# Hybrid layer with gated delta-rule, differential and memory attention branches

A Trainium2 kernel in Tile, and a series of changes to it. Each change is traced through the code, then its result is given.

The kernel normalises `x`, splits it into high and low F32R parts in `hh` and `hl`, and runs most projections through `gemm`, which accumulates split products on TensorE into a two-bank `acc` tile. Python generators hold the side work of each head (decays, block inverses, chunk scans, attention), and each `tick` inside `gemm` advances every generator by one step, which fixes the order in which the code is written. Short products use one-bank PSUM tiles from `sd`; VectorE and ScalarE evacuate them, GpSimd helps to combine the results, and DRAM scratch tiles reshape the 32×32 blocks. Tile derives the semaphores and slot waits from the tile accesses. The three branches are gated and summed through `yscr`, then projected by `w_out`, normalised and added to `x`.

## The inputs

The reference program's inputs, by name, type and shape:

~~~text
x: float32 [1, 1024, 1024]
mem: float32 [1, 256, 1024]
pre_norm_w: float32 [1, 1024]
post_norm_w: float32 [1, 1024]
w_in: float32 [1, 1024, 13328]
gdn_conv_w: float32 [1, 4, 3072]
gdn_a_log: float32 [1, 8]
gdn_dt_bias: float32 [1, 8]
gdn_norm_w: float32 [1, 128]
diff_lambda: float32 [1, 4, 64]
diff_norm_w: float32 [1, 128]
mem_norm_w: float32 [1, 1024]
w_mem_kv: float32 [1, 1024, 2048]
w_br_gdn: float32 [1, 1024, 1024]
w_br_diff: float32 [1, 1024, 1024]
w_br_mem: float32 [1, 1024, 1024]
w_out: float32 [1, 1024, 1024]
~~~

## The kernel

This version passes the check below.

~~~python
import math
from contextlib import ExitStack
import concourse.bass as bass
import concourse.tile as tile
from concourse import mybir
from concourse.masks import make_identity
from concourse._compat import with_exitstack
F32 = mybir.dt.float32
F32R = mybir.dt.float32r
AF = mybir.ActivationFunctionType
ALU = mybir.AluOpType
PSUM = bass.MemoryType.PSUM
DRAM = bass.MemoryType.DRAM
P = 128
S = 1024
D = 1024
KT = D // P
NT = S // P
H = 8
MEM = 256
EPS = 1e-6
NEG = -1.0e30
LAM_INIT = 0.8 - 0.6 * math.exp(-0.3 * 0)
C_QKV = 0
C_AB = 3072
C_Z = 3088
C_DQ = C_Z + 1024
C_DK = C_DQ + 1024
C_DV = C_DK + 1024
C_DZ = C_DV + 1024
C_MQ = C_DZ + 1024
C_MZ = C_MQ + 1024
C_G = C_MZ + 1024
def bc(ap, n):
    return ap.unsqueeze(2).to_broadcast([ap.shape[0], ap.shape[1], n])
def bm(ap, m):
    return ap.unsqueeze(1).to_broadcast([ap.shape[0], m, ap.shape[1]])
@with_exitstack
def hybrid_layer_kernel(
    ctx: ExitStack,
    tc: tile.TileContext,
    x, mem, pre_w, post_w, w_in, conv_w, a_log, dt_bias, gdn_w, lam_v, diff_w,
    mem_w, w_kv, w_bg, w_bd, w_bm, w_out, out,
):
    nc = tc.nc
    x, mem, w_in, conv_w, lam_v, w_kv, w_bg, w_bd, w_bm, w_out, out = (
        t[0] for t in (x, mem, w_in, conv_w, lam_v, w_kv, w_bg, w_bd, w_bm, w_out, out)
    )
    def pool(name, bufs=1, space=None):
        kw = {} if space is None else {"space": space}
        return tc.tile_pool(name=name, bufs=bufs, **kw)
    cp = ctx.enter_context(pool("const"))
    hp = ctx.enter_context(pool("hp"))
    yp = ctx.enter_context(pool("yp"))
    op = ctx.enter_context(pool("op"))
    wp = ctx.enter_context(pool("wp"))
    sm = ctx.enter_context(pool("sm"))
    dp = ctx.enter_context(pool("dp", space=DRAM))
    accp = ctx.enter_context(pool("accp", space=PSUM))
    sidp = ctx.enter_context(pool("sidp", space=PSUM))
    uid = [0]
    def nm(s):
        uid[0] += 1
        return f"{s}_{uid[0]}"
    def ot(shape=(P, 8, P), dt=F32):
        return op.tile(list(shape), dt, name=nm("o"), tag="o", bufs=8)
    def qt(shape=(P, S), dt=F32):
        return op.tile(list(shape), dt, name=nm("q"), tag="q", bufs=8)
    def ht():
        return hp.tile([P, D], F32R, name=nm("h"), tag="h", bufs=16)
    def yt(shape=(P, S), dt=F32):
        return yp.tile(list(shape), dt, name=nm("y"), tag="y", bufs=8)
    def acc():
        return accp.tile([P, S], F32, name=nm("acc"), tag="acc", bufs=2)
    def sd():
        return sidp.tile([P, 4, P], F32, name=nm("sd"), tag="sd", bufs=4)
    def small(shape, tag, bufs=2, dt=F32):
        return sm.tile(list(shape), dt, name=nm(tag), tag=tag, bufs=bufs)
    def cst(shape, name, dt=F32):
        return cp.tile(list(shape), dt, name=name, tag=name)
    V, A, G, T = nc.vector, nc.scalar, nc.gpsimd, nc.tensor
    ident = cst([P, P], "ident")
    make_identity(nc, ident)
    tri = cst([P, P], "tri")
    G.memset(tri, 1.0)
    G.affine_select(tri, tri, pattern=[[1, P]], compare_op=ALU.is_ge, fill=0.0, base=0, channel_multiplier=-1)
    mneg = cst([P, P], "mneg")
    G.memset(mneg, 0.0)
    G.affine_select(mneg, mneg, pattern=[[1, P]], compare_op=ALU.is_ge, fill=NEG, base=0, channel_multiplier=-1)
    ones = cst([P, P], "ones")
    G.memset(ones, 1.0)
    mhalf = cst([P, 8], "mhalf")
    G.memset(mhalf, -0.5)
    phalf = cst([P, 8], "phalf")
    G.memset(phalf, 0.5)
    NR = 96 + 8 + 8 + 1 + 1
    xts = [ot((P, D)) for _ in range(NT)]
    for t in range(3):
        nc.sync.dma_start(xts[t], x[t * P:(t + 1) * P, :])
    rows = yt([NR, P])
    nc.sync.dma_start(rows[0:96, :], conv_w.rearrange("j (t p) -> (j t) p", p=P))
    nc.sync.dma_start(rows[96:104, :], pre_w.rearrange("o (t p) -> (o t) p", p=P))
    nc.sync.dma_start(rows[104:112, :], mem_w.rearrange("o (t p) -> (o t) p", p=P))
    nc.sync.dma_start(rows[112:113, :], gdn_w)
    nc.sync.dma_start(rows[113:114, :], diff_w)
    for t in range(3, NT):
        nc.sync.dma_start(xts[t], x[t * P:(t + 1) * P, :])
    cols = cst([P, NR], "cols")
    pr = sd()
    T.transpose(pr[:, 0, :NR], rows, ident[:NR, :NR])
    V.tensor_copy(cols, pr[:, 0, :NR])
    prew = cols[:, 96:104]
    memw = cols[:, 104:112]
    gdnw = cols[:, 112:113]
    dfw = cst([P, 1], "dfw")
    V.tensor_scalar(dfw, cols[:, 113:114], 1.0 - LAM_INIT, None, op0=ALU.mult)
    def rpow(out_, in_, mul, add, half):
        t = small([P, 8], "rp", 4)
        n = in_.shape[-1]
        V.tensor_scalar(t[:, :n], in_, mul, add, op0=ALU.mult, op1=ALU.add)
        G.tensor_tensor(out_, t[:, :n], half[:, :n], op=ALU.pow)
    def wsplit(src):
        shape = list(src.shape)
        raw = wp.tile(shape, F32, name=nm("wr"), tag="wr", bufs=3)
        nc.sync.dma_start(raw, src)
        hi = wp.tile(shape, F32R, name=nm("wh"), tag="wh", bufs=2)
        A.copy(hi, raw)
        lo = wp.tile(shape, F32R, name=nm("wl"), tag="wl", bufs=2)
        V.tensor_tensor(lo, raw, hi.bitcast(F32), op=ALU.subtract)
        return hi, lo
    def wcols(w, j, col, ncol=P):
        return w[j * 512:(j + 1) * 512, col:col + ncol].rearrange("(k p) c -> p k c", p=P)
    threads = []
    def spawn(gen):
        threads.append(gen)
    def tick():
        for g in list(threads):
            if next(g, threads) is threads:
                threads.remove(g)
    def until(cond):
        while not cond():
            tick()
    def flush():
        until(lambda: not threads)
    def pause(n):
        for _ in range(n):
            yield
    def late(n, gen):
        yield from pause(n)
        yield from gen
    def gemm(w, col, hh, hl):
        ps = acc()
        for j in range(2):
            hi, lo = wsplit(wcols(w, j, col))
            for kk in range(4):
                k = 4 * j + kk
                for f in range(2):
                    sl = slice(f * 512, f * 512 + 512)
                    T.matmul(ps[:, sl], lhsT=hi[:, kk], rhs=hh[k][:, sl], start=(k == 0), stop=False)
                    T.matmul(ps[:, sl], lhsT=hi[:, kk], rhs=hl[k][:, sl], start=False, stop=False)
                for f in range(2):
                    sl = slice(f * 512, f * 512 + 512)
                    T.matmul(ps[:, sl], lhsT=lo[:, kk], rhs=hh[k][:, sl], start=False, stop=(k == 7))
                tick()
        return ps
    hh = [ht() for _ in range(KT)]
    hl = [ht() for _ in range(KT)]
    for g4 in range(2):
        xs = []
        for t4 in range(4):
            t = 4 * g4 + t4
            xt = xts[t]
            ss = small([P, 1], "ss", 4)
            A.activation(qt((P, D)), xt, AF.Square, accum_out=ss)
            rs = small([P, 1], "rs", 4)
            rpow(rs, ss, 1.0 / D, EPS, mhalf)
            V.tensor_scalar(xt, xt, rs, None, op0=ALU.mult)
            xs.append(xt)
        for k in range(KT):
            pt = sd()
            for t4 in range(4):
                T.transpose(pt[:, t4], xs[t4][:, k * P:(k + 1) * P], ident)
            sl = slice(g4 * 512, g4 * 512 + 512)
            pf = pt.rearrange("p a b -> p (a b)")
            A.activation(hh[k][:, sl], pf, AF.Copy, scale=prew[:, k:k + 1])
            V.scalar_tensor_tensor(hl[k][:, sl], pf, prew[:, k:k + 1], hh[k][:, sl].bitcast(F32),
                                   op0=ALU.mult, op1=ALU.subtract)
    os = {}
    def channels(n, o, wcol):
        res = qt()
        for b in range(2):
            pt = sd()
            for c4 in range(4):
                T.transpose(pt[:, c4], o[:, 4 * b + c4], ident)
            A.activation(res[:, b * 512:(b + 1) * 512], pt.rearrange("p a b -> p (a b)"), AF.Copy, scale=wcol)
            if b == 0:
                yield
        os[n] = res
    yscr = dp.tile([KT, P, S], F32, name="yscr")
    yh, yl = [], []
    gts = {}
    def zmul(n, zcol, tile_):
        pz = gemm(w_in, zcol + n * P, hh, hl)
        sz = tile_()
        A.activation(sz, pz, AF.Silu)
        until(lambda: n in os)
        V.tensor_tensor(os[n], os[n], sz, op=ALU.mult)
    def gate(bi, n):
        pg = gemm(w_in, C_G + bi * D + n * P, hh, hl)
        gt = xtile()
        A.activation(gt, pg, AF.Sigmoid)
        gts[n] = gt
    def branch(bi, w_b, ahead, beside=None):
        oh, ol = [], []
        for n in range(KT):
            o = os.pop(n)
            hi = yt(dt=F32R)
            A.copy(hi, o)
            lo = ot((P, S), F32R)
            V.tensor_tensor(lo, o, hi.bitcast(F32), op=ALU.subtract)
            oh.append(hi)
            ol.append(lo)
        for n in range(KT):
            if n == 4 and beside:
                spawn(beside())
            for m in range(n + ahead + 1):
                if m < KT and m >= n and m not in gts:
                    gate(bi, m)
            if bi:
                yp_ = xtile()
                nc.sync.dma_start(yp_, yscr[n])
            pb = gemm(w_b, n * P, oh, ol)
            t = gts.pop(n)
            V.tensor_tensor(t, pb, t, op=ALU.mult)
            if bi:
                G.tensor_tensor(t, t, yp_, op=ALU.add)
            if bi < 2:
                nc.sync.dma_start(yscr[n], t)
            else:
                new = (lambda: qt((P, S), F32R)) if n < 4 else ht
                hi, lo = new(), new()
                A.copy(hi, t)
                V.tensor_tensor(lo, t, hi.bitcast(F32), op=ALU.subtract)
                yh.append(hi)
                yl.append(lo)
    with ExitStack() as gx:
        gp = gx.enter_context(pool("gp"))
        def vtile(shape=(P, S), dt=F32):
            return gp.tile(list(shape), dt, name=nm("v"), tag="v", bufs=4)
        def et(shape=(P, 512), dt=F32):
            return gp.tile(list(shape), dt, name=nm("e"), tag="e", bufs=3)
        wab = et((P, KT, 2, 16), F32R)
        raw = et((P, KT, 16))
        nc.sync.dma_start(raw, w_in[:, C_AB:C_AB + 16].rearrange("(k p) c -> p k c", p=P))
        A.copy(wab[:, :, 0], raw)
        V.tensor_tensor(wab[:, :, 1], raw, wab[:, :, 0].bitcast(F32), op=ALU.subtract)
        pab = acc()
        for k in range(KT):
            for f in range(2):
                sl = slice(f * 512, f * 512 + 512)
                w2 = wab[:, k].rearrange("p a b -> p (a b)")
                T.matmul(pab[:32, sl], lhsT=w2, rhs=hh[k][:, sl], start=(k == 0), stop=False)
                T.matmul(pab[:32, sl], lhsT=w2, rhs=hl[k][:, sl], start=False, stop=(k == 7))
        ab = gp.tile([P, NT, 16], F32, name="ab")
        hdt = cst([P, 2, 8], "hdt")
        nc.sync.dma_start(hdt[:, 0], a_log.to_broadcast([P, 8]))
        nc.sync.dma_start(hdt[:, 1], dt_bias.to_broadcast([P, 8]))
        nea = cst([P, 8], "nea")
        def hc(name):
            return gp.tile([P, 8, NT], F32, name=name)
        beta, negG, negeG, eGl, eLG = (hc(n) for n in ("beta", "negG", "negeG", "eGl", "eLG"))
        gscr = dp.tile([64, P], F32, name="gscr")
        ready = set()
        blk = tri.rearrange("p (a i) -> p a i", a=4)
        def decays():
            abT = vtile((32, S))
            A.copy(abT, pab[:32])
            yield
            pt = sd()
            pv = pt.rearrange("p a b -> p (a b)")[:, :256].rearrange("p (c e) -> p c e", e=32)
            for c in range(NT):
                T.transpose(pv[:, c], abT[:, c * P:(c + 1) * P], ident[:32, :32])
            ab0 = et((P, NT, 16))
            A.copy(ab0, pv[:, :, 0:16])
            V.tensor_tensor(ab, pv[:, :, 16:32], ab0, op=ALU.add)
            A.activation(nea, hdt[:, 0], AF.Exp)
            V.tensor_scalar(nea, nea, -1.0, None, op0=ALU.mult)
            yield
            scratch = et((P, 6, 8, NT))
            gg, xa, e, s, u, acc_s = (scratch[:, n] for n in range(6))
            aT = ab[:, :, 0:8].rearrange("p c h -> p h c")
            bT = ab[:, :, 8:16].rearrange("p c h -> p h c")
            A.activation(beta, bT, AF.Exp, scale=-1.0)
            V.tensor_scalar(beta, beta, 1.0, None, op0=ALU.add)
            V.reciprocal(beta, beta)
            V.tensor_tensor(xa, aT, bc(hdt[:, 1], NT), op=ALU.add)
            V.tensor_scalar(e, xa, -1.0, None, op0=ALU.mult)
            V.tensor_tensor(e, e, xa, op=ALU.min)
            A.activation(e, e, AF.Exp)
            V.tensor_scalar(u, e, 2.0, None, op0=ALU.add)
            V.reciprocal(u, u)
            V.tensor_tensor(s, e, u, op=ALU.mult)
            V.tensor_tensor(u, s, s, op=ALU.mult)
            V.tensor_scalar(acc_s, u, 1.0 / 19, 1.0 / 17, op0=ALU.mult, op1=ALU.add)
            for n in (15, 13, 11, 9, 7, 5, 3, 1):
                V.tensor_tensor(acc_s, acc_s, u, op=ALU.mult)
                V.tensor_scalar(acc_s, acc_s, 1.0 / n, None, op0=ALU.add)
            V.tensor_tensor(acc_s, acc_s, s, op=ALU.mult)
            V.tensor_scalar(xa, xa, 0.0, None, op0=ALU.max)
            V.tensor_scalar(acc_s, acc_s, 2.0, None, op0=ALU.mult)
            V.tensor_tensor(xa, xa, acc_s, op=ALU.add)
            V.tensor_tensor(gg, xa, bc(nea, NT), op=ALU.mult)
            gflat = gg.rearrange("p h c -> p (h c)")
            yield from pause(4)
            pg = sd()
            T.matmul(pg[:, 0, :64], lhsT=tri, rhs=gflat, start=True, stop=True)
            T.matmul(pg[:, 1, :64], lhsT=ones, rhs=gflat, start=True, stop=True)
            T.matmul(pg[:64, 2, :], lhsT=gflat, rhs=tri, start=True, stop=True)
            f64 = lambda t: t.rearrange("p h c -> p (h c)")
            V.tensor_scalar(f64(negG), pg[:, 0, :64], -1.0, None, op0=ALU.mult)
            A.activation(f64(negeG), pg[:, 0, :64], AF.Exp)
            A.activation(f64(eGl), pg[:, 1, :64], AF.Exp)
            V.tensor_scalar(negeG, negeG, -1.0, None, op0=ALU.mult)
            V.tensor_tensor(f64(eLG), pg[:, 1, :64], f64(negG), op=ALU.add)
            A.activation(eLG, eLG, AF.Exp)
            gT = et((64, P))
            A.copy(gT, pg[:64, 2, :])
            nc.sync.dma_start(gscr, gT)
            G.memset(tri, 1.0)
            G.affine_select(blk, blk, pattern=[[-32, 4], [0, 32]], compare_op=ALU.is_ge, fill=0.0, base=0,
                            channel_multiplier=1)
            G.affine_select(blk, blk, pattern=[[32, 4], [0, 32]], compare_op=ALU.is_ge, fill=0.0, base=31,
                            channel_multiplier=-1)
            ready.add("decays")
        spawn(decays())
        def conv_head(col, tile_):
            t = (col - C_QKV) // P
            ps = gemm(w_in, col, hh, hl)
            a = tile_((P, S))
            wj = lambda j: cols[:, j * 24 + t:j * 24 + t + 1]
            A.activation(a, ps, AF.Copy, scale=wj(3))
            for s_ in (1, 2, 3):
                V.scalar_tensor_tensor(a[:, s_:], ps[:, :S - s_], wj(3 - s_), a[:, s_:],
                                       op0=ALU.mult, op1=ALU.add)
            A.activation(a, a, AF.Silu)
            return a
        fj, nk = hc("fj"), hc("nk")
        lscr = [dp.tile([4, 4, 8, 32, 32], F32, name=nm("lscr")) for _ in range(2)]
        xscr = [dp.tile([2, 4, 4, 8, 32, 32], F32, name=nm("xscr")) for _ in range(2)]
        def transposed(src, b, ps):
            for c4 in range(4):
                c = 4 * b + c4
                T.transpose(ps[:, c4], src[:, c * P:(c + 1) * P], ident)
        def squares(src, ss):
            for b in range(2):
                ps = sd()
                transposed(src, b, ps)
                sq = et((P, 4, P))
                A.activation(sq, ps, AF.Square)
                V.tensor_reduce(ss[:, 4 * b:4 * b + 4], sq, axis=mybir.AxisListType.X, op=ALU.add)
                yield
        def decay(h, gm):
            nc.sync.dma_start(gm, gscr[8 * h:8 * h + 8, :].rearrange("c i -> (c i)").partition_broadcast(P))
            yield from pause(2)
            V.tensor_tensor(gm, gm, bm(mneg, 8), op=ALU.add)
            yield from pause(1)
            for c in range(8):
                A.activation(gm[:, c], gm[:, c], AF.Exp, bias=negG[:, h, c:c + 1])
        def chunk_products(b, dst, kT, rt, gm, diag=None):
            pl = sd()
            for c4 in range(4):
                cs = slice((4 * b + c4) * P, (4 * b + c4 + 1) * P)
                T.matmul(pl[:, c4], lhsT=kT[:, cs], rhs=rt[:, cs], start=True, stop=True)
            bs = slice(4 * b, 4 * b + 4)
            V.tensor_tensor(dst[:, bs], pl, gm[:, bs], op=ALU.mult)
            if diag is not None:
                for c4 in range(4):
                    c = 4 * b + c4
                    V.tensor_tensor_reduce(pl[:, c4], pl[:, c4], ident, 1.0, 0.0, op0=ALU.mult, op1=ALU.add,
                                           accum_out=diag[:, c:c + 1])
        kT, LTs, XT, vs, qs = {}, {}, {}, {}, {}
        pre = {}
        def key(h):
            kT[h] = conv_head(C_QKV + 1024 + h * P, yt)
            spawn(key_side(h))
        def key_side(h):
            while "decays" not in ready:
                yield
            yield from pause(3)
            L = LTs[h] = ot()
            yield from decay(h, L)
            ssk = small([P, 8], "ssk")
            for b in range(2):
                chunk_products(b, L, kT[h], kT[h], L, ssk)
                yield
            V.tensor_scalar(fj[:, h], ssk, EPS, None, op0=ALU.add)
            V.reciprocal(fj[:, h], fj[:, h])
            V.tensor_tensor(fj[:, h], fj[:, h], beta[:, h], op=ALU.mult)
            G.tensor_tensor(L, L, bc(fj[:, h], P), op=ALU.mult)
            rpow(nk[:, h], ssk, 1.0, EPS, phalf)
            yield
            for b in range(4):
                sl = slice(32 * b, 32 * b + 32)
                nc.sync.dma_start(lscr[h // 4][b, h % 4].rearrange("c j i -> j c i"), L[sl, :, sl])
            ready.add(("key", h))
        def inverses(g):
            while not all(("key", 4 * g + h4) in ready for h4 in range(4)):
                yield
            nb = qt((P, 32, 32))
            xb = qt((P, 32, 32))
            yield
            nc.sync.dma_start(nb, lscr[g].rearrange("b h c j i -> (b h c) j i"))
            G.memset(xb, 0.0)
            G.memset(xb.rearrange("p i c -> p (i c)")[:, 0:1024:33], 1.0)
            tmp = yt((P, 256))
            yield from pause(2)
            for j in range(31):
                m, n = 31 - j, j + 1
                tv = tmp[:, :m * n].rearrange("p (i c) -> p i c", c=n)
                V.tensor_tensor(tv, bc(nb[:, j, j + 1:32], n), bm(xb[:, j, 0:n], m), op=ALU.mult)
                V.tensor_tensor(xb[:, j + 1:32, 0:n], xb[:, j + 1:32, 0:n], tv, op=ALU.subtract)
                if 5 < j < 26 or j % 2:
                    yield
            V.tensor_copy(nb.rearrange("p c i -> p i c"), xb)
            yield
            nc.sync.dma_start(xscr[g][0].rearrange("b h c j i -> (b h c) j i"), nb)
            nc.sync.dma_start(xscr[g][1].rearrange("b h c j i -> (b h c) j i"), xb)
            yield
            for h4 in (0, 2):
                yield from combine(g, h4)
        def combine(g, h4):
            hs = (4 * g + h4, 4 * g + h4 + 1)
            Xd = yt((P, 2, 8, 64))
            G.memset(Xd, 0.0)
            for n, h in enumerate(hs):
                XT[h] = qt((P, 8, P))
                G.memset(XT[h], 0.0)
            yield
            for n, h in enumerate(hs):
                for b in range(4):
                    sl = slice(32 * b, 32 * b + 32)
                    nc.sync.dma_start(XT[h][sl, :, sl], xscr[g][0, b, h4 + n].rearrange("c j i -> j c i"))
                    if b < 3:
                        cs = slice(32 * (b % 2), 32 * (b % 2) + 32)
                        nc.sync.dma_start(Xd[sl, n, :, cs], xscr[g][1, b, h4 + n].rearrange("c i j -> i c j"))
            WX = et((P, 2, 2, 4, 32))
            Wd, Xs = WX[:, 0], WX[:, 1]
            for n in range(2):
                for p_ in range(2):
                    nc.sync.dma_start(Xs[:, n, 2 * p_:2 * p_ + 2],
                                      xscr[g][0, 2 * p_ + 1, h4 + n].rearrange("(q a) j i -> (a j) q i", a=4))
            XB = yt((P, 8, 4, 32))
            Lo = XB.rearrange("p g a i -> p (g a i)")[:, :512].rearrange("p (n c i) -> p n c i", n=2, c=8)
            for n, h in enumerate(hs):
                for p_ in range(2):
                    ks = slice(64 * p_, 64 * p_ + 32)
                    nc.sync.dma_start(Lo[ks, n], LTs[h][ks, :, 64 * p_ + 32:64 * p_ + 64])
            yield from pause(3)
            full = lambda p_: p_.rearrange("p a b -> p (a b)")
            Wb = et((P, 2, 2, P))
            pq = [(p_, q) for p_ in range(2) for q in range(2)]
            ws = [full(sd()).rearrange("p (n q i) -> p n q i", n=2, q=2) for _ in range(2)]
            for n in range(2):
                for q in range(2):
                    for p_, w in enumerate(ws):
                        ks, c4 = slice(64 * p_, 64 * p_ + 32), slice(4 * q, 4 * q + 4)
                        T.matmul(w[:, n, q], lhsT=Lo[ks, n, c4].rearrange("p c i -> p (c i)"), rhs=Xd[ks, n, c4, 0:32],
                                 start=True, stop=True)
            V.tensor_tensor(Wb.rearrange("p n q i -> p (n q) i"), ws[0].rearrange("p n q i -> p (n q) i"), bm(tri, 4),
                            op=ALU.mult)
            for p_, w in enumerate(ws):
                for a in range(4):
                    sl = slice(32 * a, 32 * a + 32)
                    A.copy(Wd[sl, :, 2 * p_:2 * p_ + 2], w[sl, :, :, sl])
            yield
            V.tensor_tensor(XB, Xs.rearrange("p n g i -> p (n g) i").unsqueeze(2).to_broadcast([P, 8, 4, 32]),
                            bm(tri, 8).rearrange("p m (a i) -> p m a i", a=4), op=ALU.mult)
            x0 = full(sd()).rearrange("p (n c i) -> p n c i", n=2, c=8)
            for n in range(2):
                for p_, q in pq:
                    c4, m = slice(4 * q, 4 * q + 4), 2 * p_ + q
                    if p_ == 0:
                        T.matmul(x0[32:64, n, c4], lhsT=Xs[:, n, m], rhs=Wb[:, n, q], start=True, stop=True)
                    T.matmul(x0[64 * p_:64 * p_ + 32, n, c4], lhsT=Wd[:, n, m],
                             rhs=XB[:, 4 * n + m].rearrange("p a i -> p (a i)"), start=True, stop=True)
            V.tensor_scalar(Xd[32:64, :, :, 0:32], x0[32:64], -1.0, None, op0=ALU.mult)
            for n, h in enumerate(hs):
                V.tensor_scalar(XT[h][0:32, :, 32:64], x0[0:32, n], -1.0, None, op0=ALU.mult)
                A.activation(XT[h][64:96, :, 96:128], x0[64:96, n], AF.Copy, scale=-1.0)
            yield
            W2 = XB.rearrange("p g a i -> p (g a i)").rearrange("p (n c i) -> p n c i", n=2, c=8)
            half = lambda p_: full(p_).rearrange("p (c i) -> p c i", c=8)
            for n, h in enumerate(hs):
                p2 = half(sd())
                for c in range(8):
                    T.matmul(p2[64:128, c], lhsT=LTs[h][0:64, c, 64:128], rhs=Xd[0:64, n, c], start=True, stop=True)
                A.copy(W2[64:128, n], p2[64:128])
            yield
            for n, h in enumerate(hs):
                p3 = half(sd())
                for c in range(8):
                    T.matmul(p3[0:64, c], lhsT=W2[64:128, n, c], rhs=XT[h][64:128, c, 64:128], start=True, stop=True)
                V.tensor_scalar(XT[h][0:64, :, 64:128], p3[0:64], -1.0, None, op0=ALU.mult)
            yield
            ready.update(("inv", h) for h in hs)
        def val(h):
            vs[h] = conv_head(C_QKV + 2048 + h * P, vtile)
            spawn(val_side(h))
        def val_side(h):
            yield from pause(5)
            v3 = vs[h].rearrange("p (c d) -> p c d", d=P)
            for b in range(2):
                pv_ = sd()
                transposed(vs[h], b, pv_)
                bs = slice(4 * b, 4 * b + 4)
                V.tensor_tensor(v3[:, bs], pv_, bc(nk[:, h, bs], P), op=ALU.mult)
                yield
            vs[h] = v3
            ready.add(("val", h))
        def qry(h):
            qs[h] = conv_head(C_QKV + h * P, ot)
            spawn(qry_side(h))
        def qry_side(h):
            AT = ot()
            yield from decay(h, AT)
            ssq = small([P, 8], "ssq", 4)
            yield from squares(qs[h], ssq)
            eg = [et() for _ in range(2)]
            for f in range(2):
                nc.sync.dma_start(eg[f], gscr[8 * h + 4 * f:8 * h + 4 * f + 4, :].rearrange("c i -> (c i)").partition_broadcast(P))
            yield from pause(2)
            for b in range(2):
                chunk_products(b, AT, kT[h], qs[h], AT)
                A.activation(eg[b], eg[b], AF.Exp)
                yield
            for f in range(2):
                sl = slice(f * 512, f * 512 + 512)
                G.tensor_tensor(qs[h][:, sl], qs[h][:, sl], eg[f], op=ALU.mult)
            pre[h] = (AT, ssq)
            yield
            ready.add(("qry", h))
        def scan(h0):
            hs = (h0, h0 + 1)
            while not all((w, h) in ready for w in ("val", "qry", "inv") for h in hs):
                yield
            sso = {h: small([P, 8], "sso", 4) for h in hs}
            St = {}
            for c in range(8):
                cs = slice(c * P, (c + 1) * P)
                kd, So = {}, dict(St)
                pa = sd()
                for n, h in enumerate(hs):
                    if c:
                        T.matmul(pa[:, n], lhsT=kT[h][:, cs], rhs=So[h], start=True, stop=True)
                for n, h in enumerate(hs):
                    if c < 7:
                        T.transpose(pa[:, 2 + n], kT[h][:, cs], ident)
                for n, h in enumerate(hs):
                    if c:
                        V.scalar_tensor_tensor(vs[h][:, c], pa[:, n], negeG[:, h, c:c + 1], vs[h][:, c],
                                               op0=ALU.mult, op1=ALU.add)
                    if c < 7:
                        kd[h] = small([P, P], "kd", 2)
                        A.activation(kd[h], pa[:, 2 + n], AF.Copy, scale=eLG[:, h, c:c + 1])
                yield
                py = sd()
                for n, h in enumerate(hs):
                    T.matmul(py[:, n], lhsT=XT[h][:, c], rhs=vs[h][:, c], start=True, stop=True)
                yv = small([P, 2, P], "yv", 2)
                for n, h in enumerate(hs):
                    V.tensor_scalar(yv[:, n], py[:, n], fj[:, h, c:c + 1], None, op0=ALU.mult)
                yield
                if c < 7:
                    for n, h in enumerate(hs):
                        T.matmul(py[:, 2 + n], lhsT=kd[h], rhs=yv[:, n], start=True, stop=True)
                po = sd()
                for n, h in enumerate(hs):
                    if c:
                        T.matmul(po[:, n], lhsT=qs[h][:, cs], rhs=So[h], start=True, stop=False)
                    T.matmul(po[:, n], lhsT=pre[h][0][:, c], rhs=yv[:, n], start=(c == 0), stop=True)
                for n, h in enumerate(hs):
                    if c < 7:
                        St[h] = small([P, P], f"St{n}", 2)
                        if c:
                            V.scalar_tensor_tensor(St[h], So[h], eGl[:, h, c:c + 1], py[:, 2 + n],
                                                   op0=ALU.mult, op1=ALU.add)
                        else:
                            V.tensor_copy(St[h], py[:, 2 + n])
                for n, h in enumerate(hs):
                    A.copy(vs[h][:, c], po[:, n])
                    A.activation(po[:, n], po[:, n], AF.Square, accum_out=sso[h][:, c:c + 1])
                yield
            for h in hs:
                ssq = pre[h][1]
                V.tensor_scalar(ssq, ssq, P * EPS, P * EPS * EPS, op0=ALU.mult, op1=ALU.add)
                V.scalar_tensor_tensor(sso[h], sso[h], 1.0 / P, ssq, op0=ALU.mult, op1=ALU.add)
                G.tensor_tensor(sso[h], sso[h], mhalf, op=ALU.pow)
                G.tensor_tensor(vs[h], vs[h], bc(sso[h], P), op=ALU.mult)
                spawn(late(4, channels(h, vs[h], gdnw)))
        def scans():
            for h0 in range(0, H, 2):
                yield from scan(h0)
        def blocks():
            for g in range(2):
                yield from inverses(g)
        spawn(blocks())
        spawn(scans())
        for h in range(4):
            key(h)
        for h0 in (0, 2):
            for step in (val, qry):
                step(h0)
                step(h0 + 1)
        for h in range(4, 8):
            key(h)
        for h0 in (4, 6):
            for step in (val, qry):
                step(h0)
                step(h0 + 1)
        for n in range(6):
            zmul(n, C_Z, yt)
        flush()
    xp = ctx.enter_context(pool("xp"))
    def xtile():
        return xp.tile([P, S], F32, name=nm("x"), tag="x", bufs=6)
    for n in range(6, KT):
        zmul(n, C_Z, xtile)
    gate(0, 0)
    branch(0, w_bg, 1)
    base = xtile()
    ii = xp.tile([P, S], mybir.dt.int32, name="ii", tag="x", bufs=6)
    G.iota(ii, pattern=[[1, S]], base=-896, channel_multiplier=-1)
    G.tensor_copy(base, ii)
    G.tensor_scalar(base, base, 8.0, None, op0=ALU.mult)
    G.affine_select(base, base, pattern=[[-1, S]], compare_op=ALU.is_ge, fill=NEG, base=896, channel_multiplier=1)
    lv = xp.tile([P, 4, 64], F32, name="lv", tag="x", bufs=6)
    nc.sync.dma_start(lv, lam_v.rearrange("a b -> (a b)").partition_broadcast(P))
    pr2 = xp.tile([P, 2, 64], F32, name="pr2", tag="x", bufs=6)
    V.tensor_tensor(pr2[:, 0], lv[:, 0], lv[:, 1], op=ALU.mult)
    V.tensor_tensor(pr2[:, 1], lv[:, 2], lv[:, 3], op=ALU.mult)
    l2 = small([P, 2], "l2", 1)
    V.tensor_reduce(l2, pr2, axis=mybir.AxisListType.X, op=ALU.add)
    A.activation(l2, l2, AF.Exp)
    nlam = cst([P, 1], "nlam")
    V.tensor_tensor(nlam, l2[:, 1:2], l2[:, 0:1], op=ALU.subtract)
    V.tensor_scalar(nlam, nlam, LAM_INIT, None, op0=ALU.subtract)
    def copy_head(col):
        ps = gemm(w_in, col, hh, hl)
        a = xtile()
        A.copy(a, ps)
        return a
    LO, HI = slice(0, 64), slice(64, 128)
    def split_k(col):
        ps = gemm(w_in, col, hh, hl)
        res = []
        for a, b in ((LO, HI), (HI, LO)):
            t = yt(dt=F32R)
            A.copy(t[a], ps[a])
            V.tensor_tensor(t[b], ps[a], t[a].bitcast(F32), op=ALU.subtract)
            res.append(t)
        return res
    def split_q(col, h):
        ps = gemm(w_in, col, hh, hl)
        f = 2.0 ** (h + 1)
        res = []
        ql = xp.tile([P, S], F32R, name=nm("ql"), tag="x", bufs=6)
        for a, b in ((LO, HI), (HI, LO)):
            t = yt(dt=F32R)
            A.activation(t[a], ps[a], AF.Copy, scale=f)
            A.activation(t[b], ps[a], AF.Copy, scale=f)
            V.scalar_tensor_tensor(ql[a], ps[a], f, t[a].bitcast(F32), op0=ALU.mult, op1=ALU.subtract)
            res.append(t)
        return res, ql
    def diff_side(h, q2, ql, k2, vT):
        l0 = small([P, 8], "l0")
        sso = small([P, 8], "dso")
        scl = 0.125 * 2.0 ** -(h + 1)
        s, mxs = {}, {}
        def scores(i, m):
            w = (i + 1) * P
            off = 896 - i * P
            if m == 0:
                mxs[i] = small([P, 2, 2], "mx", 4)
                if w <= 512:
                    both = ot((P, 2, 512))
                    s[i] = [both[:, 0], both[:, 1]]
                else:
                    s[i] = [ot((P, S)), ot((P, S))]
            st, mx = s[i][m], mxs[i]
            r = (LO, HI)[m]
            cuts = (0, 384, w) if w == 640 else (0, w) if w <= 512 else (0, 512, w)
            for j, (u, e) in enumerate(zip(cuts, cuts[1:])):
                ps = sd().rearrange("p a b -> p (a b)")
                T.matmul(ps[:, :e - u], lhsT=q2[m][:, i * P:(i + 1) * P], rhs=k2[m][:, u:e],
                         start=True, stop=False)
                T.matmul(ps[:, :e - u], lhsT=ql[r, i * P:(i + 1) * P], rhs=k2[m][r, u:e],
                         start=False, stop=True)
                V.tensor_tensor_reduce(st[:, u:e], ps[:, :e - u], base[:, off + u:off + e], 1.0,
                                       NEG if u == 0 else mx[:, 0, m:m + 1], op0=ALU.add, op1=ALU.max,
                                       accum_out=mx[:, j, m:m + 1])
            return w > 512
        def weights(i):
            w = (i + 1) * P
            s0, s1 = s[i]
            ng = small([P, 2], "ng", 4)
            V.tensor_scalar(ng, mxs[i][:, (w - 1) // 512], -scl, None, op0=ALU.mult)
            l1 = small([P, 1], "l1", 4)
            A.activation(s0[:, :w], s0[:, :w], AF.Exp, bias=ng[:, 0:1], scale=scl, accum_out=l0[:, i:i + 1])
            A.activation(s1[:, :w], s1[:, :w], AF.Exp, bias=ng[:, 1:2], scale=scl, accum_out=l1)
            c1 = small([P, 1], "c1", 4)
            V.reciprocal(c1, l1)
            V.scalar_tensor_tensor(c1, c1, l0[:, i:i + 1], nlam, op0=ALU.mult, op1=ALU.mult)
            V.scalar_tensor_tensor(s0[:, :w], s1[:, :w], c1, s0[:, :w], op0=ALU.mult, op1=ALU.add)
        def tokens(vt, b):
            pvv = sd()
            for c4 in range(4):
                c = 4 * b + c4
                T.transpose(pvv[:, c4], vT[:, c * P:(c + 1) * P], ident)
            A.copy(vt[:, 4 * b:4 * b + 4], pvv)
        def turn(i, b):
            pT = s[i][1].rearrange("p (a b) -> p a b", b=P)
            n = min(4, i + 1 - b)
            pp = sd()
            for c4 in range(n):
                T.transpose(pp[:, c4], s[i][0][:, (b + c4) * P:(b + c4 + 1) * P], ident)
            if b == 0:
                A.copy(pT[:, b:b + n], pp[:, :n])
            else:
                V.tensor_copy(pT[:, b:b + n], pp[:, :n])
        def values(i):
            pT = s[i][1].rearrange("p (a b) -> p a b", b=P)
            po = sd()
            for c in range(i + 1):
                T.matmul(po[:, 0], lhsT=pT[:, c], rhs=vt[:, c], start=(c == 0), stop=(c == i))
            A.copy(o[:, i], po[:, 0])
            A.activation(po[:, 0], po[:, 0], AF.Square, accum_out=sso[:, i:i + 1])
        while h and ("diff", h - 1) not in ready:
            yield
        for i in range(NT + 2):
            if i < NT:
                if scores(i, 0):
                    yield
                scores(i, 1)
                weights(i)
                if i:
                    yield
            if i == 1:
                vt = ot()
                tokens(vt, 0)
                tokens(vt, 1)
                o = ot()
            if 1 <= i <= NT:
                turn(i - 1, 0)
                yield
                if i > 4:
                    turn(i - 1, 4)
                    yield
            if i >= 2:
                values(i - 2)
                if i < NT + 1:
                    yield
        V.tensor_tensor(l0, l0, l0, op=ALU.mult)
        V.tensor_scalar(l0, l0, EPS, None, op0=ALU.mult)
        V.scalar_tensor_tensor(sso, sso, 1.0 / P, l0, op0=ALU.mult, op1=ALU.add)
        G.tensor_tensor(sso, sso, mhalf, op=ALU.pow)
        G.tensor_tensor(o, o, bc(sso, P), op=ALU.mult)
        ready.add(("diff", h))
        yield from pause(5)
        yield from channels(h, o, dfw)
    mh, ml = [], []
    def mem_norm():
        mts = []
        for t in range(2):
            mt = qt((P, D))
            nc.sync.dma_start(mt, mem[t * P:(t + 1) * P, :])
            mts.append(mt)
        for _ in range(2):
            mh.append(qt((P, 4, MEM), F32R))
            ml.append(qt((P, 4, MEM), F32R))
        yield from pause(4)
        sq = qt((P, D))
        for mt in mts:
            ss = small([P, 1], "ss", 4)
            A.activation(sq, mt, AF.Square, accum_out=ss)
            rs = small([P, 1], "rs", 4)
            rpow(rs, ss, 1.0 / D, EPS, mhalf)
            yield
            V.tensor_scalar(mt, mt, rs, None, op0=ALU.mult)
            yield
        for k2 in range(4):
            pt = sd()
            for kk in range(2):
                for t in range(2):
                    T.transpose(pt[:, 2 * kk + t], mts[t][:, (2 * k2 + kk) * P:(2 * k2 + kk + 1) * P], ident)
            for kk in range(2):
                k = 2 * k2 + kk
                src = pt[:, 2 * kk:2 * kk + 2].rearrange("p a b -> p (a b)")
                A.activation(mh[k // 4][:, k % 4], src, AF.Copy, scale=memw[:, k:k + 1])
                V.scalar_tensor_tensor(ml[k // 4][:, k % 4], src, memw[:, k:k + 1],
                                       mh[k // 4][:, k % 4].bitcast(F32), op0=ALU.mult, op1=ALU.subtract)
            yield
    for h in range(H):
        k2 = split_k(C_DK + h * P)
        q2, ql = split_q(C_DQ + h * P, h)
        if h >= 2:
            zmul(h - 2, C_DZ, xtile)
        vT = copy_head(C_DV + h * P)
        spawn(diff_side(h, q2, ql, k2, vT))
    zmul(H - 2, C_DZ, xtile)
    for n in range(3):
        gate(1, n)
    zmul(H - 1, C_DZ, xtile)
    branch(1, w_bd, 1, mem_norm)
    mk = [[ot((P, 4, MEM), F32R) for _ in range(2)] for _ in range(2)]
    flush()
    for n in range(KT):
        pm = acc()
        for j in range(2):
            hi, lo = wsplit(wcols(w_kv, j, n * P))
            for kk in range(4):
                T.matmul(pm[:, :MEM], lhsT=hi[:, kk], rhs=mh[j][:, kk], start=(j + kk == 0), stop=False)
                T.matmul(pm[:, :MEM], lhsT=hi[:, kk], rhs=ml[j][:, kk], start=False, stop=False)
                T.matmul(pm[:, :MEM], lhsT=lo[:, kk], rhs=mh[j][:, kk], start=False, stop=(j == 1 and kk == 3))
        hi, lo = (t[:, n % 4] for t in mk[n // 4])
        A.copy(hi, pm[:, :MEM])
        V.tensor_tensor(lo, pm[:, :MEM], hi.bitcast(F32), op=ALU.subtract)
    mv = [[ot((P, D), F32R) for _ in range(2)] for _ in range(2)]
    for f in range(2):
        pm = acc()
        for k in range(KT):
            hi, lo = wsplit(w_kv[k * P:(k + 1) * P, D + f * 512:D + (f + 1) * 512])
            for t in range(2):
                ts_ = slice(t * P, (t + 1) * P)
                T.matmul(pm[:, t * 512:(t + 1) * 512], lhsT=mh[k // 4][:, k % 4, ts_], rhs=hi, start=(k == 0), stop=False)
                T.matmul(pm[:, t * 512:(t + 1) * 512], lhsT=mh[k // 4][:, k % 4, ts_], rhs=lo, start=False, stop=False)
                T.matmul(pm[:, t * 512:(t + 1) * 512], lhsT=ml[k // 4][:, k % 4, ts_], rhs=hi, start=False, stop=(k == 7))
        for t in range(2):
            hi, lo = (m[:, f * 512:(f + 1) * 512] for m in mv[t])
            A.copy(hi, pm[:, t * 512:(t + 1) * 512])
            V.tensor_tensor(lo, pm[:, t * 512:(t + 1) * 512], hi.bitcast(F32), op=ALU.subtract)
    def split_head(col):
        ps = gemm(w_in, col, hh, hl)
        hi, lo = yt(dt=F32R), yt(dt=F32R)
        A.copy(hi, ps)
        V.tensor_tensor(lo, ps, hi.bitcast(F32), op=ALU.subtract)
        return hi, lo
    PASSES = ((0, 0), (0, 1), (1, 0))
    def mem_side(h, q2):
        while h and ("mem", h - 1) not in ready:
            yield
        pT = [[yt(dt=F32R) for _ in range(2)] for _ in range(2)]
        pms = {}
        def scores(i2):
            ps = sd().rearrange("p (a b) c -> p a (b c)", a=2)
            for a in range(2):
                i = 2 * i2 + a
                for d in range(2):
                    n = 2 * h + d
                    for u, v in PASSES:
                        T.matmul(ps[:, a], lhsT=q2[d][u][:, i * P:(i + 1) * P], rhs=mk[n // 4][v][:, n % 4],
                                 start=(d + u + v == 0), stop=(d + u == 2))
            mx = small([P, 2], "mmx", 4)
            V.tensor_reduce(mx, ps, axis=mybir.AxisListType.X, op=ALU.max)
            V.tensor_scalar(mx, mx, -1.0 / 16, None, op0=ALU.mult)
            pm = pms[i2] = xp.tile([P, 2, MEM], F32, name=nm("pm"), tag="x", bufs=6)
            lm = small([P, 2], "lm", 4)
            for a in range(2):
                A.activation(pm[:, a], ps[:, a], AF.Exp, bias=mx[:, a:a + 1], scale=1.0 / 16,
                             accum_out=lm[:, a:a + 1])
            V.reciprocal(lm, lm)
            G.tensor_tensor(pm, pm, bc(lm, MEM), op=ALU.mult)
        def turn(i2):
            pp = sd()
            for mt in range(2):
                for a in range(2):
                    T.transpose(pp[:, 2 * mt + a], pms[i2][:, a, mt * P:(mt + 1) * P], ident)
            for mt in range(2):
                src = pp[:, 2 * mt:2 * mt + 2].rearrange("p a b -> p (a b)")
                hi, lo = (t[:, i2 * 256:(i2 + 1) * 256] for t in pT[mt])
                A.copy(hi, src)
                V.tensor_tensor(lo, src, hi.bitcast(F32), op=ALU.subtract)
        yield from pause(2)
        for i2 in range(6):
            if i2 < 4:
                scores(i2)
                yield
            if i2 >= 2:
                turn(i2 - 2)
                yield
        for d in range(2):
            r = qt()
            cs = slice(h * 256 + d * P, h * 256 + (d + 1) * P)
            for f in range(2):
                sl = slice(f * 512, f * 512 + 512)
                po = sd().rearrange("p a b -> p (a b)")
                for mt in range(2):
                    for u, v in PASSES:
                        T.matmul(po, lhsT=mv[mt][u][:, cs], rhs=pT[mt][v][:, sl],
                                 start=(mt + u + v == 0), stop=(mt + u == 2))
                A.copy(r[:, sl], po)
                yield
            os[2 * h + d] = r
        ready.add(("mem", h))
    wh, wl = [], []
    def out_half(k, f):
        sl = slice(f * 512, f * 512 + 512)
        raw = wp.tile([P, 512], F32, name=nm("wr"), tag="wr", bufs=3)
        nc.sync.dma_start(raw, w_out[k * P:(k + 1) * P, sl])
        A.copy(wh[k][:, sl], raw)
        V.tensor_tensor(wl[k][:, sl], raw, wh[k][:, sl].bitcast(F32), op=ALU.subtract)
    def out_weights():
        for k in range(4):
            wh.append(ht())
            wl.append(ht())
            for f in range(2):
                out_half(k, f)
                yield from pause(2)
    for h in range(4):
        spawn(mem_side(h, [split_head(C_MQ + h * 256 + d * P) for d in range(2)]))
        if h:
            for n in (2 * h - 2, 2 * h - 1):
                zmul(n, C_MZ, xtile)
    for n in range(2):
        gate(2, n)
    for n in (6, 7):
        zmul(n, C_MZ, xtile)
    branch(2, w_bm, 3, out_weights)
    flush()
    for k in range(4, KT):
        wh.append(yt(dt=F32R))
        wl.append(ot((P, D), F32R))
        for f in range(2):
            out_half(k, f)
    pw = xtile()
    nc.sync.dma_start(pw, post_w.to_broadcast([P, D]))
    def finish(t, po):
        ts_ = slice(t * P, (t + 1) * P)
        xr = xtile()
        nc.sync.dma_start(xr, x[ts_, :])
        res = xtile()
        rs = small([P, 1], "frs", 2)
        A.activation(res, po, AF.Square, accum_out=rs)
        rpow(rs, rs, 1.0 / D, EPS, mhalf)
        V.scalar_tensor_tensor(res, po, rs, pw, op0=ALU.mult, op1=ALU.mult)
        G.tensor_tensor(res, res, xr, op=ALU.add)
        nc.sync.dma_start(out[ts_, :], res)
    def products(po, t, ks):
        ts_ = slice(t * P, (t + 1) * P)
        for k in ks:
            for lt, rt in ((yh, wh), (yh, wl), (yl, wh)):
                for f in range(2):
                    T.matmul(po[:, f * 512:(f + 1) * 512], lhsT=lt[k][:, ts_], rhs=rt[k][:, f * 512:(f + 1) * 512],
                             start=(k == 0 and lt is yh and rt is wh), stop=(k == 7 and lt is yl))
    pos = [acc(), acc()]
    for t in range(2):
        products(pos[t], t, range(4))
    for t in range(2):
        products(pos[t], t, range(4, KT))
        finish(t, pos[t])
    for t in range(2, NT):
        po = acc()
        products(po, t, range(KT))
        finish(t, po)
_INS = ["x", "mem", "pre_norm_w", "post_norm_w", "w_in", "gdn_conv_w", "gdn_a_log", "gdn_dt_bias", "gdn_norm_w",
        "diff_lambda", "diff_norm_w", "mem_norm_w", "w_mem_kv", "w_br_gdn", "w_br_diff", "w_br_mem", "w_out"]
_OUT = (1, 1024, 1024)
def kernel(**inputs):
    import numpy as _np
    import concourse.bacc as _bacc
    from concourse.bass_utils import run_bass_kernel_spmd as _run
    nc = _bacc.Bacc("TRN2", target_bir_lowering=False, num_devices=1)
    arrays, args = {}, []
    for name in _INS:
        a = _np.ascontiguousarray(inputs[name])
        arrays[f"in_{name}_dram"] = a
        args.append(nc.dram_tensor(f"in_{name}_dram", a.shape, mybir.dt.from_np(a.dtype), kind="ExternalInput").ap())
    args.append(nc.dram_tensor("out_0_dram", _OUT, F32, kind="ExternalOutput").ap())
    with tile.TileContext(nc) as tc:
        hybrid_layer_kernel(tc, *args)
    r = _run(nc, [arrays], core_ids=[0])
    return r.results[0]["out_0_dram"]
~~~

## The check

Each version is built for the chip and then run in the instruction-level simulator with its race detector on. The run must end, and the outputs must be finite and agree with the reference within bounds. A version can fail by a data race (a PSUM bank conflict among them), a semaphore race, a deadlock, NaN or inf, wrong values, a read of memory that it has not written, or a refusal by the build. The simulator fills memory that was never written with NaN and refuses most reads of bytes that still belong to an earlier tile. Tile gives a tile its slot at its first write; tiles of one tag take their slots in the order in which the code first writes them, while other ready work may be reordered; a deadlock over slots is found when the kernel is built.

## Change 1, to the kernel above

~~~diff
--- before.py
+++ after.py
@@ -271,7 +271,6 @@
         beta, negG, negeG, eGl, eLG = (hc(n) for n in ("beta", "negG", "negeG", "eGl", "eLG"))
         gscr = dp.tile([64, P], F32, name="gscr")
         ready = set()
-        blk = tri.rearrange("p (a i) -> p a i", a=4)
         def decays():
             abT = vtile((32, S))
             A.copy(abT, pab[:32])
@@ -326,11 +325,6 @@
             gT = et((64, P))
             A.copy(gT, pg[:64, 2, :])
             nc.sync.dma_start(gscr, gT)
-            G.memset(tri, 1.0)
-            G.affine_select(blk, blk, pattern=[[-32, 4], [0, 32]], compare_op=ALU.is_ge, fill=0.0, base=0,
-                            channel_multiplier=1)
-            G.affine_select(blk, blk, pattern=[[32, 4], [0, 32]], compare_op=ALU.is_ge, fill=0.0, base=31,
-                            channel_multiplier=-1)
             ready.add("decays")
         spawn(decays())
         def conv_head(col, tile_):
@@ -374,10 +368,9 @@
             bs = slice(4 * b, 4 * b + 4)
             V.tensor_tensor(dst[:, bs], pl, gm[:, bs], op=ALU.mult)
             if diag is not None:
-                for c4 in range(4):
-                    c = 4 * b + c4
-                    V.tensor_tensor_reduce(pl[:, c4], pl[:, c4], ident, 1.0, 0.0, op0=ALU.mult, op1=ALU.add,
-                                           accum_out=diag[:, c:c + 1])
+                tmp = et((P, 4, P))
+                V.tensor_tensor(tmp, pl, bm(ident, 4), op=ALU.mult)
+                V.tensor_reduce(diag[:, bs], tmp, axis=mybir.AxisListType.X, op=ALU.add)
         kT, LTs, XT, vs, qs = {}, {}, {}, {}, {}
         pre = {}
         def key(h):
@@ -443,52 +436,29 @@
                     if b < 3:
                         cs = slice(32 * (b % 2), 32 * (b % 2) + 32)
                         nc.sync.dma_start(Xd[sl, n, :, cs], xscr[g][1, b, h4 + n].rearrange("c i j -> i c j"))
-            WX = et((P, 2, 2, 4, 32))
-            Wd, Xs = WX[:, 0], WX[:, 1]
-            for n in range(2):
-                for p_ in range(2):
-                    nc.sync.dma_start(Xs[:, n, 2 * p_:2 * p_ + 2],
-                                      xscr[g][0, 2 * p_ + 1, h4 + n].rearrange("(q a) j i -> (a j) q i", a=4))
-            XB = yt((P, 8, 4, 32))
-            Lo = XB.rearrange("p g a i -> p (g a i)")[:, :512].rearrange("p (n c i) -> p n c i", n=2, c=8)
-            for n, h in enumerate(hs):
-                for p_ in range(2):
-                    ks = slice(64 * p_, 64 * p_ + 32)
-                    nc.sync.dma_start(Lo[ks, n], LTs[h][ks, :, 64 * p_ + 32:64 * p_ + 64])
             yield from pause(3)
             full = lambda p_: p_.rearrange("p a b -> p (a b)")
-            Wb = et((P, 2, 2, P))
-            pq = [(p_, q) for p_ in range(2) for q in range(2)]
-            ws = [full(sd()).rearrange("p (n q i) -> p n q i", n=2, q=2) for _ in range(2)]
-            for n in range(2):
-                for q in range(2):
-                    for p_, w in enumerate(ws):
-                        ks, c4 = slice(64 * p_, 64 * p_ + 32), slice(4 * q, 4 * q + 4)
-                        T.matmul(w[:, n, q], lhsT=Lo[ks, n, c4].rearrange("p c i -> p (c i)"), rhs=Xd[ks, n, c4, 0:32],
-                                 start=True, stop=True)
-            V.tensor_tensor(Wb.rearrange("p n q i -> p (n q) i"), ws[0].rearrange("p n q i -> p (n q) i"), bm(tri, 4),
-                            op=ALU.mult)
-            for p_, w in enumerate(ws):
-                for a in range(4):
-                    sl = slice(32 * a, 32 * a + 32)
-                    A.copy(Wd[sl, :, 2 * p_:2 * p_ + 2], w[sl, :, :, sl])
-            yield
-            V.tensor_tensor(XB, Xs.rearrange("p n g i -> p (n g) i").unsqueeze(2).to_broadcast([P, 8, 4, 32]),
-                            bm(tri, 8).rearrange("p m (a i) -> p m a i", a=4), op=ALU.mult)
-            x0 = full(sd()).rearrange("p (n c i) -> p n c i", n=2, c=8)
-            for n in range(2):
-                for p_, q in pq:
-                    c4, m = slice(4 * q, 4 * q + 4), 2 * p_ + q
-                    if p_ == 0:
-                        T.matmul(x0[32:64, n, c4], lhsT=Xs[:, n, m], rhs=Wb[:, n, q], start=True, stop=True)
-                    T.matmul(x0[64 * p_:64 * p_ + 32, n, c4], lhsT=Wd[:, n, m],
-                             rhs=XB[:, 4 * n + m].rearrange("p a i -> p (a i)"), start=True, stop=True)
+            pair = lambda p_: full(p_).rearrange("p (n c i) -> p n c i", n=2, c=8)
+            both = [(n, c, LTs[hs[n]], XT[hs[n]]) for n in range(2) for c in range(8)]
+            W = et((P, 2, 8, 32))
+            w0, w1 = pair(sd()), pair(sd())
+            for n, c, L, X in both:
+                T.matmul(w0[32:64, n, c], lhsT=L[0:32, c, 32:64], rhs=Xd[0:32, n, c, 0:32], start=True, stop=True)
+                T.matmul(w1[96:128, n, c], lhsT=L[64:96, c, 96:128], rhs=Xd[64:96, n, c, 0:32], start=True, stop=True)
+            V.tensor_copy(W[32:64], w0[32:64])
+            A.copy(W[96:128], w1[96:128])
+            yield
+            x0, x1 = pair(sd()), pair(sd())
+            for n, c, L, X in both:
+                T.matmul(x0[0:32, n, c], lhsT=W[32:64, n, c], rhs=X[32:64, c, 32:64], start=True, stop=True)
+                T.matmul(x0[32:64, n, c], lhsT=X[32:64, c, 32:64], rhs=W[32:64, n, c], start=True, stop=True)
+                T.matmul(x1[64:96, n, c], lhsT=W[96:128, n, c], rhs=X[96:128, c, 96:128], start=True, stop=True)
             V.tensor_scalar(Xd[32:64, :, :, 0:32], x0[32:64], -1.0, None, op0=ALU.mult)
             for n, h in enumerate(hs):
                 V.tensor_scalar(XT[h][0:32, :, 32:64], x0[0:32, n], -1.0, None, op0=ALU.mult)
-                A.activation(XT[h][64:96, :, 96:128], x0[64:96, n], AF.Copy, scale=-1.0)
-            yield
-            W2 = XB.rearrange("p g a i -> p (g a i)").rearrange("p (n c i) -> p n c i", n=2, c=8)
+                A.activation(XT[h][64:96, :, 96:128], x1[64:96, n], AF.Copy, scale=-1.0)
+            yield
+            W2 = yt((P, 2, 8, 64))
             half = lambda p_: full(p_).rearrange("p (c i) -> p c i", c=8)
             for n, h in enumerate(hs):
                 p2 = half(sd())
~~~

The change removes the rewrite of `tri` into a block mask, computes the key diagonal through a `tmp` tile and a reduction, and replaces the masked, gathered products of `combine` by 32×32 products per chunk. Two things are to be checked: whether each product in `w0`, `w1`, `x0` and `x1` has the operands and partitions its readers need, and whether the `e` and `y` slots for `tmp`, `W` and `W2` always come free.

`w0[32:64, n, c]` contracts `L[0:32, c, 32:64]`, which is L10 transposed, with X0 in `Xd[0:32]`, giving L10·X0; `w1[96:128]` gives L32·X2. With `W` stationary and X1 transposed moving, `x0[0:32]` is (X1·L10·X0) transposed, as `XT` stores it; swapped operands put the plain block in `x0[32:64]` for `Xd`. `x1[64:96]` is the transposed product for blocks 2 and 3. The Trainium skill's PSUM page forbids two row tiles in one bank at once: `x0` is fed only from partitions 32:64, and the other row tiles write separate tiles. After its setup, `tri` has no reader outside `decays`.

Each `gemm` gives eight ticks. `tmp` is written and reduced within one step, between ticks 15 and 40 and between 111 and 136. `W` lives at ticks 77–78 and 85–86, and 96 ticks later. The `eg` pairs live at 62–66, 70–74, 94–98, 102–106, and 96 ticks later. `sq` lives within one step, ahead of its head's `eg`. These never meet, so at most two of three `e` slots are held. In `y`, four `kT`, `Xd` and `W2` make six of eight.

Verdict: it passes the check.

Result: the version passed the check.

## Change 2, to the kernel above

~~~diff
--- before.py
+++ after.py
@@ -374,10 +374,9 @@
             bs = slice(4 * b, 4 * b + 4)
             V.tensor_tensor(dst[:, bs], pl, gm[:, bs], op=ALU.mult)
             if diag is not None:
-                for c4 in range(4):
-                    c = 4 * b + c4
-                    V.tensor_tensor_reduce(pl[:, c4], pl[:, c4], ident, 1.0, 0.0, op0=ALU.mult, op1=ALU.add,
-                                           accum_out=diag[:, c:c + 1])
+                tmp = et((P, 4, P))
+                V.tensor_tensor(tmp, pl, bm(ident, 4), op=ALU.mult)
+                V.tensor_reduce(diag[:, bs], tmp, axis=mybir.AxisListType.X, op=ALU.add)
         kT, LTs, XT, vs, qs = {}, {}, {}, {}, {}
         pre = {}
         def key(h):
~~~

The change computes `diag` in `chunk_products` with one masked product into a new `e` tile `tmp` and one reduction over its last axis, in place of four `tensor_tensor_reduce` calls per block. Two things are to be checked: whether `tmp` can always get one of the three `e` slots that `WX`, `Wb`, `sq` and `eg` also use, and whether the reduction puts each chunk's diagonal in its own column of `diag`.

Each `gemm` gives eight ticks, and `key_side` reaches `chunk_products` in steps 7 and 8 after its spawn. So `tmp` is written between ticks 15 and 40 for heads 0–3 and between 111 and 136 for heads 4–7, and is reduced in the same step. The `eg` pairs live from step 6 to step 10 of `qry_side`: ticks 62–66, 70–74, 94–98, 102–106, and 96 ticks later. `WX` lives at 74–78 and 82–86, `Wb` at the last two ticks of each, and both again 96 later. `sq` is consumed in its own step. `tmp` therefore meets no other live `e` tile. The fullest points, ticks 74 and 170, each have `WX` and two `eg` tiles in three slots. At 512 F32 per partition `tmp` is no larger than the default `et()`.

`pl[:, c4]` holds the key products of chunk `4 * b + c4`, and `bm(ident, 4)` keeps only column p on row p. The reduction removes the last axis alone, leaving four values for `diag[:, bs]`, one per chunk. Two calls fill all eight columns.

Verdict: it passes the check.

Result: the version passed the check.

## Change 3, on top of change 1

~~~diff
--- before.py
+++ after.py
@@ -368,9 +368,10 @@
             bs = slice(4 * b, 4 * b + 4)
             V.tensor_tensor(dst[:, bs], pl, gm[:, bs], op=ALU.mult)
             if diag is not None:
-                tmp = et((P, 4, P))
-                V.tensor_tensor(tmp, pl, bm(ident, 4), op=ALU.mult)
-                V.tensor_reduce(diag[:, bs], tmp, axis=mybir.AxisListType.X, op=ALU.add)
+                for c4 in range(4):
+                    c = 4 * b + c4
+                    V.tensor_tensor_reduce(pl[:, c4], pl[:, c4], ident, 1.0, 0.0, op0=ALU.mult, op1=ALU.add,
+                                           accum_out=diag[:, c:c + 1])
         kT, LTs, XT, vs, qs = {}, {}, {}, {}, {}
         pre = {}
         def key(h):
~~~

The change computes `diag` in `chunk_products` with four `tensor_tensor_reduce` calls that write their products back into `pl`, in place of a masked product into the `e` tile `tmp` and one reduction. Two things are to be checked: whether `dst` has taken its product from `pl` before `pl` is overwritten, and whether the `e` tiles that remain still get and release their three slots in the order written.

Four matmuls write `pl`, then `V.tensor_tensor(dst[:, bs], pl, gm[:, bs], op=ALU.mult)` reads all of it, and only the lines after that overwrite it. All five readers sit on VectorE, whose queue the Trainium skill's PSUM page calls strict FIFO, and Tile records the overwrite as following the read. Each `tensor_tensor_reduce` reads and writes the same `pl[:, c4]`, disjoint from the other three, with F32 output and `ident` in SBUF as its other tensor. Its sum goes to `diag[:, c:c + 1]`, one column per chunk, and nothing reads `pl` afterwards. So `dst` has its product from the unmasked scores.

The `e` tiles left are those of `decays` and its inputs, finished by tick 7, then `sq`, `eg` and `W`. Counting eight ticks per `gemm`, the `eg` pairs live at 62–66, 70–74, 94–98 and 102–106, while `W` lives at 77–78 and 85–86; heads 4–7 repeat this 96 ticks later. `sq` lives within one step, ahead of its head's `eg`. At most two of three slots are held.

Verdict: it passes the check.

Result: the version passed the check.

## Change 4, on top of change 2

~~~diff
--- before.py
+++ after.py
@@ -326,11 +326,6 @@
             gT = et((64, P))
             A.copy(gT, pg[:64, 2, :])
             nc.sync.dma_start(gscr, gT)
-            G.memset(tri, 1.0)
-            G.affine_select(blk, blk, pattern=[[-32, 4], [0, 32]], compare_op=ALU.is_ge, fill=0.0, base=0,
-                            channel_multiplier=1)
-            G.affine_select(blk, blk, pattern=[[32, 4], [0, 32]], compare_op=ALU.is_ge, fill=0.0, base=31,
-                            channel_multiplier=-1)
             ready.add("decays")
         spawn(decays())
         def conv_head(col, tile_):
@@ -458,20 +453,17 @@
             full = lambda p_: p_.rearrange("p a b -> p (a b)")
             Wb = et((P, 2, 2, P))
             pq = [(p_, q) for p_ in range(2) for q in range(2)]
-            ws = [full(sd()).rearrange("p (n q i) -> p n q i", n=2, q=2) for _ in range(2)]
-            for n in range(2):
-                for q in range(2):
-                    for p_, w in enumerate(ws):
-                        ks, c4 = slice(64 * p_, 64 * p_ + 32), slice(4 * q, 4 * q + 4)
-                        T.matmul(w[:, n, q], lhsT=Lo[ks, n, c4].rearrange("p c i -> p (c i)"), rhs=Xd[ks, n, c4, 0:32],
-                                 start=True, stop=True)
-            V.tensor_tensor(Wb.rearrange("p n q i -> p (n q) i"), ws[0].rearrange("p n q i -> p (n q) i"), bm(tri, 4),
-                            op=ALU.mult)
-            for p_, w in enumerate(ws):
+            for n, h in enumerate(hs):
+                w = sd()
+                for p_, q in pq:
+                    ks, c4 = slice(64 * p_, 64 * p_ + 32), slice(4 * q, 4 * q + 4)
+                    T.matmul(w[:, 2 * p_ + q], lhsT=Lo[ks, n, c4].rearrange("p c i -> p (c i)"), rhs=Xd[ks, n, c4, 0:32],
+                             start=True, stop=True)
+                V.tensor_tensor(Wb[:, n], w[:, 0:2], bm(tri, 2), op=ALU.mult)
                 for a in range(4):
                     sl = slice(32 * a, 32 * a + 32)
-                    A.copy(Wd[sl, :, 2 * p_:2 * p_ + 2], w[sl, :, :, sl])
-            yield
+                    A.copy(Wd[sl, n], w[sl, :, sl])
+                yield
             V.tensor_tensor(XB, Xs.rearrange("p n g i -> p (n g) i").unsqueeze(2).to_broadcast([P, 8, 4, 32]),
                             bm(tri, 8).rearrange("p m (a i) -> p m a i", a=4), op=ALU.mult)
             x0 = full(sd()).rearrange("p (n c i) -> p n c i", n=2, c=8)
~~~

The change drops the rewrite of `tri` at the end of `decays` and forms the first products of `combine` one head at a time, in one PSUM tile `w` per head instead of one per `p_`. Two things are to be checked: whether the matmuls from both partition ranges `ks` may share the bank of `w`, and whether `tri` holds the mask that the products into `Wb` and `XB` need.

`w = sd()` is a `[P, 4, P]` F32 tile, 512 values or 2 KiB per partition, so all four `w[:, 2 * p_ + q]` lie in one bank. `pq` runs (0, 0), (0, 1), (1, 0), (1, 1). The second matmul has its stationary operand in partitions 0:32 and writes `w[:, 1]`; the third has it in 64:96 and writes `w[:, 2]`. Each writes 128 columns on all 128 partitions. Both are on TensorE's queue with no wait that orders the third after the second, and different row tiles of the array in one tiling mode run concurrently. The Trainium skill's PSUM page states that two row tiles writing one bank and quadrant together collide, and disjoint columns do not separate them. This race is met in the first head's `w`.

`tri` is a second fault. Without the rewrite it still keeps every column at or right of the row, while `Wb` and `XB` need 32×32 diagonal blocks: some other chunks' products stay and nearly half of each wanted block is zeroed. The mask is first applied after all four matmuls into `w`, so the bank conflict comes first.

Verdict: it fails with a data race.

Result: the version failed with a data race.

~~~text
PsumBankConflict: PSUM bank conflict (core 0): PE WRITE(sd_228_1474) and the earlier PE WRITE(sd_228_1474) both use PSUM bank 7, partitions 0-31, and nothing orders them: the earlier instruction is PE instruction #687 and engine PE is only synchronized with PE instructions through #668. PSUM collision: two Tensor Engine matmuls from different row tiles (stationary operands at SBUF partitions 0 and 64, tiling mode 32x128) write the same PSUM bank quadrant (partitions 0-127 and 0-127) without ordering. The PE array runs different row tiles of one tiling mode concurrently; on trn2 this is NRT error 1004 (PSUM_COLLISION) at 4 or more fp32 columns per matmul and silently wrong sums at 1-2 columns. Order the two with a semaphore wait, or put them on different banks. (neuron-cc's scheduler fences such pairs, in a pass concourse does not run; Tile serializes the accesses to each PSUM bank.)
[cut]
~~~
